# A change to a kernel

A Trainium2 kernel in raw Bass. Each change is traced through the code before it is run; then its result is given, and at the end why.

## The inputs

From the reference program:

~~~python
D_MODEL = 1024
BATCH = 1
SEQ = 2048
DEPTH = 2
DEC_BATCH = 8
DEC_SEQ = 8
PAST_LEN = 16384
PAGE_SIZE = 128
N_EVEN = (DEPTH + 1) // 2
N_ODD = DEPTH // 2
RET_HEADS = 4
RET_DK = 64
RET_DV = 128
RET_CHUNK = 64
RET_ROPE_BASE = 10000.0
RET_Q = RET_HEADS * RET_DK
RET_V = RET_HEADS * RET_DV
RWKV_HEADS = 8
RWKV_N = 64
RWKV_W = RWKV_HEADS * RWKV_N
RWKV_LORA_W = 64
RWKV_LORA_A = 64
RWKV_GN_EPS = 64e-5
SHIFT_W = 3 * RWKV_W + RWKV_LORA_W + RWKV_LORA_A
GDN_HEADS = 8
GDN_DK = 128
GDN_DV = 128
GDN_CONV = 4
GDN_CHUNK = 64
GDN_QK = GDN_HEADS * GDN_DK
GDN_VW = GDN_HEADS * GDN_DV
GDN_QKV = 2 * GDN_QK + GDN_VW
E_IN = 2 * RET_Q + 2 * RET_V + SHIFT_W + RWKV_W
E_MIX = RET_V + RWKV_W
O_IN = GDN_QKV + GDN_VW + 2 * GDN_HEADS
O_MIX = GDN_VW
NORM_EPS = 1e-6
L2_EPS = 1e-12
kernel_name = 'hybrid_retention_rwkv7_gdn_step'
~~~

The reference program's inputs, by name, type and shape:

~~~text
x_prompt: float32 [1, 2048, 1024]
x_sample: float32 [8, 8, 1024]
state_ret: float32 [1, 8, 4, 64, 128]
state_rwkv: float32 [1, 8, 8, 64, 64]
state_shift: float32 [1, 8, 1664]
state_gdn: float32 [1, 8, 8, 128, 128]
state_conv: float32 [1, 8, 3, 3072]
norm_e: float32 [1, 1024]
w_in_e: float32 [1, 1024, 3712]
rwkv_mu: float32 [1, 1664]
rwkv_w0: float32 [1, 512]
rwkv_w2: float32 [1, 64, 512]
rwkv_a0: float32 [1, 512]
rwkv_a2: float32 [1, 64, 512]
rwkv_kk: float32 [1, 512]
rwkv_ka: float32 [1, 512]
rwkv_rk: float32 [1, 8, 64]
rwkv_ln_w: float32 [1, 512]
rwkv_ln_b: float32 [1, 512]
ret_norm_w: float32 [1, 512]
w_out_e: float32 [1, 1024, 1024]
norm_o: float32 [1, 1024]
w_in_o: float32 [1, 1024, 4112]
gdn_conv_w: float32 [1, 4, 3072]
gdn_a_log: float32 [1, 8]
gdn_dt_bias: float32 [1, 8]
gdn_norm_w: float32 [1, 128]
w_out_o: float32 [1, 1024, 1024]
final_norm: float32 [1024]
~~~

## The kernel

This version passes the check below. Parts that the changes do not touch are left out, as marked.

~~~python
import concourse.bass as bass
import numpy as np
from concourse import mybir
from contextlib import ExitStack
F32 = mybir.dt.float32
F32R = mybir.dt.float32r
ALU = mybir.AluOpType
ACT = mybir.ActivationFunctionType
AXX = mybir.AxisListType.X
P = 128
D = 1024
KD = D // P
SEQ, DEC_B, DEC_T = 2048, 8, 8
NS = DEC_B * DEC_T
PT = SEQ // P
NT = PT + 1
# ... lines 17 to 19 left out
RH, RDK, RDV = 4, 64, 128
# ... lines 21 to 24 left out
GH, GD = 8, 128
NQ = 3 * GH
GCONV = 4
FRONT = 8
O_TOK = GH * GD + 2 * GH
PAST = 16384
def new_semaphore(nc, sems, name):
    sems.append(nc.alloc_semaphore(name))
    return sems[-1]
def end_phase(nc, sems):
# ... lines 35 to 57 stand in the diff
    sems = []
    with ctx:
        def sb(n, shape):
            return ctx.enter_context(nc.sbuf_tensor(f"{name}_{n}", shape, F32))
        def sem(n):
# ... lines 63 to 82 stand in the diff
        stat = [sb(f"stat{j}", [P, 4]) for j in range(XB)]
# ... lines 84 to 105 stand in the diff
        s_rr = sem("rstd_row_loaded")
        s_rt = sem("root_taken")
        s_xn = sem("xn_ready")
        s_tr = sem("xn_turned")
        s_xh = sem("xn_rounded")
        s_xs = sem("xn_split")
        s_full = sem("slots_full")
        s_ev = [sem(f"slots_read_by_{e}") for e in ("act", "dve")]
        s_gt = sem("gates_tanh")
        s_tap = sem("convolved")
        s_th = sem("conv_tanh")
        s_silu = sem("conv_activated")
        s_st = [sem(f"stage{j}_stored") for j in range(STAGES)]
        s_id = sem("ident_ready")
        s_eps = sem("eps_ready")
        s_zero = sem("zeros_ready")
        s_zst = sem("zeros_stored")
# ... lines 123 to 133 stand in the diff
            for u in range(n_tok, n_units):
                for b in range(units[u][1] // P):
                    for c in range(NCH):
                        yield u, ("ch", b, c)
# ... lines 138 to 147 stand in the diff
            return int(late) if what[0] == "ch" else n % 2
        READ, counts = {}, [0, 0]
        for n, (u, what) in ORDER:
            e = reader(n, u, what)
            counts[e] += 1
            READ[n] = e, counts[e]
        GATE = {}
        for n, (u, what) in ORDER:
            if what[0] == "tok" and gate_cols(u):
                GATE[n] = len(GATE) + 1
        def parts(u):
            return [(i, PARTS * u + i, slice(i * HK, (i + 1) * HK)) for i in range(PARTS)]
# ... lines 160 to 170 stand in the diff
            nc.gpsimd.memset(zero[:], 0.0).then_inc(s_zero, 1)
            nc.gpsimd.memset(ident[:], 0.0)
            pool.drain()
            nc.gpsimd.affine_select(out=ident[:], in_=ident[:], compare_op=ALU.not_equal, fill=1.0, base=0,
# ... lines 175 to 186 stand in the diff
                load_xt(0)
                sp.dma_start(norm_ch[:], norm_row).then_inc(s_norm, 16)
            else:
                load_x(0)
                sp.dma_start(norm_sb, norm_row).then_inc(s_norm, 16)
            for i, r, ks in parts(0):
# ... lines 193 to 202 stand in the diff
                    sp.wait_ge(s_tr, what[1] + 1)
                    load_x(what[1] + XB)
# ... lines 205 to 213 stand in the diff
                    sp.wait_ge(s_ev[READ[n][0]], READ[n][1])
                    dst = tok_out[what[1] * P:(what[1] + 1) * P, c:c + w]
                else:
                    sp.wait_ge(s_silu if conv else s_tap, n - FIRST_CH + 1)
                    b, at = (c - tok_cols) // P + what[1], what[2] * CHN
                    w = min(w, SEQ + NS - at)
                    dst = ch_out[:, b, FRONT + at:FRONT + at + w]
                sp.dma_start(dst, stage[j][:, 0:w]).then_inc(s_st[j], 16)
                if what[0] != "tok" and what[2] == 0:
                    sp.dma_start(ch_out[:, b, 0:FRONT], zero[:, 0:FRONT]).then_inc(s_zst, 16)
                    sp.dma_start(ch_out[:, b, FRONT + SEQ + NS:], zero[:]).then_inc(s_zst, 16)
            sp.dma_start(rows_p, last_p[:]).then_inc(s_so, 16)
            sp.dma_start(rows_s, halo[:]).then_inc(s_so, 16)
            sp.wait_ge(s_so, 32)
            for j in range(STAGES):
                sp.wait_ge(s_st[j], 16 * len(range(j, len(ORDER), STAGES)))
            sp.wait_ge(s_zst, 32 * ch_blocks)
        def stage_free(eng, n):
            if n >= STAGES:
                eng.wait_ge(s_st[n % STAGES], 16 * (n // STAGES))
        def evacuate(eng, copy, n, u, what):
            w = width(u, what)
            eng.wait_ge(s_full, n + 1)
            stage_free(eng, n)
            copy(stage[n % STAGES][:, 0:w], slot[n % SLOTS][:, 0:w]).then_inc(s_ev[READ[n][0]], 1)
        LASTC = SEQ - (NCH - 1) * CHN
        def by_sequence(ap):
            return ap.rearrange("p (q t) -> p q t", q=DEC_B)
        def conv_width(c):
            return CHN if c < NCH - 1 else LASTC + NS
        @block.scalar
        def _(act):
            def A(o, i, f, **kw):
# ... lines 247 to 256 stand in the diff
                if late:
                    act.wait_ge(s_xn, t + 1)
                else:
                    act.wait_ge(s_tr, t + 1)
                A(xnT_hi[:, :, t * P:(t + 1) * P].bitcast(F32R), xT[t % XB] if late else turned[:], ACT.Copy).then_inc(s_xh, 1)
# ... lines 262 to 279 stand in the diff
                act.wait_ge(s_full, n + 1)
                if c == 0:
                    if block_ < 2:
                        act.wait_ge(s_tr, NT)
                    else:
                        act.wait_ge(s_tap, NCH * (block_ - 1))
                w = min(CHN, SEQ - c * CHN)
                last = A(row[block_ % 2][:, HALO + c * CHN:HALO + c * CHN + w], ps[:, 0:w], ACT.Copy)
                if c == NCH - 1:
                    if block_:
                        act.wait_ge(s_tap, NCH * block_)
                    else:
                        act.wait_ge(s_cw, 32)
                    own = by_sequence(ps[:, w:w + NS])
                    A(x11[:, :, 0:HALO], halo[:, block_], ACT.Copy)
                    A(x11[:, :, HALO:], own, ACT.Copy)
                    A(last_p[:, block_], ps[:, w - HALO:w], ACT.Copy)
                    act.drain()
                    last = A(halo[:, block_], own[:, :, DEC_T - HALO:], ACT.Copy)
                last.then_inc(s_ev[0], 1)
            def conv_tanh(n, c):
                i = n - FIRST_CH
# ... lines 302 to 305 left out
                A(tanh[i % 2][:, 0:w], stage[n % STAGES][:, 0:w], ACT.Tanh, scale=0.5).then_inc(s_th, 1)
            act.wait_ge(s_eps, 1)
            A(stat[0][:, 3:4], eps[:], ACT.Sqrt)
            if late:
                round_x(0)
                round_weights(0)
            else:
                root(0)
                round_weights(0, slice(0, 2))
# ... lines 315 to 321 stand in the diff
                    act.dma_start(xT[what[1] % XB], x_in[:, what[1] + XB]).then_inc(s_xt[what[1] % XB], 16)
                if u == 0 and what[1] + 1 < NT:
                    round_x(what[1] + 1)
                    if not late and what[1] + 2 < NT:
# ... lines 326 to 336 stand in the diff
                    gate(n, u, what[1])
                elif what[0] == "ch" and late:
                    pass
                elif what[0] == "ch":
                    lay_row(n, u, what[1], what[2])
                    if conv and n > FIRST_CH:
                        conv_tanh(n - 1, (n - 1 - FIRST_CH) % NCH)
                elif READ[n][0] == 0 and late:
                    act.wait_ge(s_rs, what[1] + 1)
                    evacuate(act, lambda o, i: A(o, i, ACT.Copy, scale=rstd[:, 0, what[1]:what[1] + 1]), n, u, what)
                elif READ[n][0] == 0:
                    evacuate(act, lambda o, i: A(o, i, ACT.Copy), n, u, what)
            if conv:
                conv_tanh(len(ORDER) - 1, NCH - 1)
        @block.vector
        def _(dve):
# ... lines 353 to 359 stand in the diff
                    dve.wait_ge(s_xt[t % XB], 16 * (t // XB + 1))
                    nc.vector.tensor_tensor(xT[t % XB], xT[t % XB], bc(norm_ch[:], P), ALU.mult).then_inc(s_xn, 1)
                    return
                dve.wait_ge(s_rt, t + 1)
                nc.vector.reciprocal(s[:, 2:3], s[:, 1:2])
                dve.drain()
                stt(xt, xt, s[:, 2:3], norm_sb, ALU.mult, ALU.mult).then_inc(s_xn, 1)
            def take_rstd(t):
                s = stat[t % XB]
                dve.wait_ge(s_rt, t + 1)
                nc.vector.reciprocal(rstd[:, 0, t:t + 1], s[:, 1:2])
                dve.drain()
                nc.vector.tensor_scalar(rstd[:, 1, t:t + 1], rstd[:, 0, t:t + 1], 0.5, None, ALU.mult, ALU.bypass).then_inc(s_rs, 1)
                dve.drain()
            def split_x(t):
                at = slice(t * P, (t + 1) * P)
                dve.wait_ge(s_xh, t + 1)
# ... lines 377 to 392 stand in the diff
                last.then_inc(s_ev[1], 1)
            def lay_row(n, u, b, c):
                i, ps = n - FIRST_CH, slot[n % SLOTS]
                to = row[i // NCH % 2]
                dve.wait_ge(s_full, n + 1)
                w = min(CHN, SEQ - c * CHN)
                last = nc.vector.tensor_tensor(to[:, HALO + c * CHN:HALO + c * CHN + w], ps[:, 0:w],
                                               rstd_row[:, c * CHN:c * CHN + w], ALU.mult)
                if c == NCH - 1:
                    nc.vector.tensor_copy(x11[:, :, 0:HALO], halo[:, i // NCH])
                    last = nc.vector.tensor_tensor(x11[:, :, HALO:], by_sequence(ps[:, w:w + NS]), by_sequence(rstd_row[:, SEQ:SEQ + NS]), ALU.mult)
                    dve.drain()
                    nc.vector.tensor_copy(last_p[:, i // NCH], to[:, SEQ:SEQ + HALO])
                    nc.vector.tensor_copy(halo[:, i // NCH], x11[:, :, DEC_T:])
                last.then_inc(s_ev[1], 1)
                dve.drain()
            def convolve(n, c):
                i = n - FIRST_CH
                b, to = i // NCH, stage[n % STAGES]
                if not late:
                    dve.wait_ge(s_ev[0], READ[n][1])
                stage_free(dve, n)
                for tap in range(taps):
                    k = cw[:, tap, b:b + 1]
                    at = c * CHN + tap
                    w = min(CHN, SEQ - c * CHN)
                    pairs = [(to[:, 0:w], row[b % 2][:, at:at + w])]
                    if c == NCH - 1:
                        pairs.append((by_sequence(to[:, w:w + NS]), x11[:, :, tap:tap + DEC_T]))
                    for o, src in pairs:
                        if tap == 0:
                            last = nc.vector.tensor_scalar(o, src, k, None, ALU.mult, ALU.bypass)
                        else:
                            last = stt(o, src, k, o, ALU.mult, ALU.add)
                    if tap < taps - 1:
                        dve.drain()
                last.then_inc(s_tap, 1)
            def conv_silu(n, c):
                i = n - FIRST_CH
                to = stage[n % STAGES][:, 0:conv_width(c)]
                dve.wait_ge(s_th, i + 1)
                stt(to, tanh[i % 2][:, 0:conv_width(c)], 1.0, to, ALU.add, ALU.mult).then_inc(s_silu, 1)
            if late:
                scale_x(0)
                split_weights(0)
                split_x(0)
                scale_x(1)
            else:
                dve.wait_ge(s_norm, 16)
                scale_x(0)
                split_weights(0, slice(0, 2))
# ... lines 444 to 450 stand in the diff
                    if what[1] + 2 < NT and not late:
# ... lines 452 to 461 stand in the diff
                    gate(n, u, what[1])
                elif what[0] == "ch":
                    if n == FIRST_CH:
                        dve.wait_ge(s_cw, 32)
                        if late:
                            dve.wait_ge(s_rr, 16)
# ... lines 468 to 473 stand in the diff
                    if late:
                        lay_row(n, u, what[1], what[2])
                    convolve(n, what[2])
                    if conv and n > FIRST_CH:
                        conv_silu(n - 1, (n - 1 - FIRST_CH) % NCH)
                elif READ[n][0] == 1 and late:
                    evacuate(dve, lambda o, i: nc.vector.tensor_scalar(o, i, rstd[:, 0, what[1]:what[1] + 1], None, ALU.mult, ALU.bypass), n, u, what)
                elif READ[n][0] == 1:
                    evacuate(dve, nc.vector.tensor_copy, n, u, what)
# ... lines 483 to 485 left out
        def _(pe):
            def transpose_tile(t):
                pe.wait_ge(s_xn, t + 1)
                if t:
                    pe.wait_ge(s_xs, t)
                for k in range(KD):
                    last = nc.tensor.transpose(turned[:, k, :], x_sb[t % XB][:, k * P:(k + 1) * P], ident[:])
                last.then_inc(s_tr, 1)
            def keep_awake(count):
                for _ in range(count):
                    nc.tensor.matmul(slot[SLOTS - 1][:, 0:P], ident[:], ident[:], start=True, stop=True)
            def product(n, u, what):
# ... lines 498 to 522 stand in the diff
                last.then_inc(s_full, 1)
            pe.wait_ge(s_id, 1)
            if late:
                keep_awake(24)
                for n, (u, what) in ORDER:
                    product(n, u, what)
            else:
                keep_awake(14)
                transpose_tile(0)
                keep_awake(10)
# ... lines 533 to 539 left out
def bc(ap, n):
    shape = list(ap.shape)
    return ap.unsqueeze(len(shape)).to_broadcast(shape + [n])
def bc1(ap, n):
    shape = list(ap.shape)
    return ap.unsqueeze(1).to_broadcast([shape[0], n] + shape[1:])
# ... lines 546 to 573 left out
def even_block_tables():
    t = np.arange(Q)
    low = [((t[:, None] // seg == t[None, :] // seg) & (t[:, None] < t[None, :])).astype(np.float32) for seg in (P, DEC_T)]
# ... lines 577 to 580 left out
def seq_table():
    t = np.arange(P)
    return np.stack([t // DEC_T == q for q in range(DEC_B)], 1).astype(np.float32)
def rotary_table():
# ... lines 585 to 587 left out
    pos = np.concatenate([np.arange(SEQ), np.tile(PAST + np.arange(DEC_T), DEC_B), np.zeros(P - NS)]).astype(np.float32)
# ... lines 589 to 594 left out
def mix_even_phase(nc, t_in, out):
    ctx = ExitStack()
    sems = []
    with ctx:
        def sb(n, shape):
            return ctx.enter_context(nc.sbuf_tensor(f"me_{n}", shape, F32))
        def sem(n):
            return new_semaphore(nc, sems, f"me_{n}")
# ... lines 603 to 607 left out
        x_sb = sb("x", [P, D])
        xs = [sb(f"xs{j}", [P, NSH, P]) for j in range(2)]
        w_hi = sb("w_hi", [P, KD, D])
        w_lo = sb("w_lo", [P, KD // 2, D])
# ... lines 612 to 652 left out
        ks = sb("ks", [P, RH, RDK])
# ... lines 654 to 666 left out
        mean, var, root, rstd = st[:, 0:8], st[:, 8:20], st[:, 20:32], st[:, 32:44]
# ... lines 668 to 697 left out
        s_c = [sem(f"constants{j}_loaded") for j in range(3)]
        s_lin = [sem(f"low_rank_channels{j}_loaded") for j in range(2)]
        s_rows = sem("rows_scaled")
        s_w = [sem(f"output_weights{j}_loaded") for j in range(KD)]
        s_wh = sem("output_weights_rounded")
        s_ws = sem("output_weights_split")
        s_wl = [sem(f"output_weights{j}_rest_stored") for j in range(KD)]
        s_ring = [sem(f"ring{j}_loaded") for j in range(2)]
        s_piece = sem("piece_projected")
        s_qk = sem("queries_keys_loaded")
        s_tv = [sem(f"values{j}_loaded") for j in range(2)]
        s_g = sem("gates_loaded")
        s_x = sem("x_loaded")
        s_tab = sem("sample_tables_loaded")
        s_xs = [sem(f"channels{j}_loaded") for j in range(2)]
# ... lines 713 to 728 left out
        s_smr = [sem(f"sample_ret_state{j}_loaded") for j in range(2)]
# ... lines 730 to 749 left out
        def await_(eng, name, n):
            if n >= 0:
                eng.wait_ge(E[name], n + 1)
# ... lines 753 to 757 left out
        STREAMED = (2, 3, 6, 7)
        @block.sync
        def _(sp):
            def load_xs(q):
# ... lines 762 to 767 left out
                sp.dma_start(xs[q % 2][:, 0:NSH - 1, :], t_in["ch_e"][:, 0:NSH - 1, at]).then_inc(s_xs[q % 2], 16)
# ... lines 769 to 773 left out
            def load_tok(m):
# ... lines 775 to 780 left out
                sp.dma_start(tv[m % 2][:], t_in["tok_e"][m * P:(m + 1) * P, W:D]).then_inc(s_tv[m % 2], 16)
            def load_g(n):
                await_(sp, "mixed", n - 1)
                await_(sp, "ret_mixed", n - 1)
                sp.dma_start(g[:], t_in["tok_e"][n * P:(n + 1) * P, D:2 * D]).then_inc(s_g, 16)
            def load_x(t):
                if t:
                    sp.wait_ge(E["h_stored"], 16 * t)
                else:
                    sp.wait_ge(s_ws, 6)
                sp.dma_start(x_sb[:], t_in["x"][t * P:(t + 1) * P, :]).then_inc(s_x, 16)
            def load_ring(r):
                tile, j = r // 4, STREAMED[r % 4]
                if r >= 2:
                    sp.wait_ge(s_piece, (r - 2) // 4 * KD + STREAMED[(r - 2) % 4] + 1)
                if tile == 0:
                    sp.wait_ge(s_wl[j], 16)
                sp.dma_start(ring[r % 2][:], piece(t_in["w_lo"], j)).then_inc(s_ring[r % 2], 16)
            def store_h(p):
                await_(sp, "h_ready", p)
                sp.dma_start(out["h"][p * P:(p + 1) * P, :], x_sb[:]).then_inc(E["h_stored"], 16)
# ... lines 802 to 805 left out
            for p, t, n, m, q in STEPS:
# ... lines 807 to 814 left out
                if m == 0:
                    for j in range(KD):
                        sp.dma_start(raw_w[j], piece(t_in["w_out_e"], j)).then_inc(s_w[j], 16)
                if n == 0:
                    for j in STREAMED:
                        sp.wait_ge(s_ws, j + 1)
                        sp.dma_start(piece(t_in["w_lo"], j), raw_w[j]).then_inc(s_wl[j], 16)
# ... lines 822 to 870 left out
        def _(pool):
# ... lines 872 to 918 left out
            def rotate(m):
# ... lines 920 to 933 left out
                nc.gpsimd.tensor_tensor(o[:, :, :, 1], r[2], r[3], ALU.add).then_inc(E["rt_read"], 1)
            def scale_keys(m):
# ... lines 936 to 940 left out
                mul(ks[:], qk[:, 4:8, :], bc(T("kdec", m), RDK)).then_inc(E["rotated"], 1)
            def ret_by_sequence(h):
# ... lines 943 to 949 left out
                mul(vmr[h], bc1(tv[PT % 2][0:NS, h * RDV:(h + 1) * RDV], 4), bc(seq4[0:NS], RDV)).then_inc(s_mr, 1)
            def values_by_sequence(h):
# ... lines 952 to 956 left out
                mul(val4[h], bc1(tokV[0][0:NS, h, :], 4), bc(seq4[0:NS], WN)).then_inc(s_v4, 1)
            def new_wk_state(b):
                pool.wait_ge(s_ma, b + 1)
                mul(srw[b], srw[b], bc(ex0[:, b, DEC_T:NS + 1:DEC_T], WN)).then_inc(s_mc, 1)
# ... lines 961 to 968 left out
            for p, t, n, m, q in STEPS:
# ... lines 970 to 982 left out
                if t == 0:
                    pool.wait_ge(s_ws, 5)
# ... lines 985 to 1000 left out
        def _(act):
            def A(o, i, f, **kw):
                return nc.scalar.activation(o, i, f, **kw)
            def low_rank_input(q):
                act.wait_ge(s_lin[q % 2], 16 * (q // 2 + 1))
                lin = xs[q % 2][0:64, NSH - 1, :]
                A(lin, lin, ACT.Tanh).then_inc(E["lin_ready"], 1)
# ... lines 1008 to 1015 left out
            def log_decays(m):
                A(th[:, 0], th[:, 0], ACT.Identity, scale=LW_SCALE, bias=fix[:, 16:17]).then_inc(E["lw_ready"], 1)
# ... lines 1018 to 1036 left out
            def squared_keys(m):
                await_(act, "kk_raw", m)
                await_(act, "sums_ready", m - 1)
                A(sq[:], kkr[:], ACT.Square).then_inc(E["squares_ready"], 1)
# ... lines 1041 to 1044 left out
            def squared_outputs(t):
                await_(act, "centered", t)
                A(yq[:], yb[:], ACT.Square).then_inc(E["y_squared"], 1)
# ... lines 1048 to 1051 left out
            def turned_q_k(n):
                await_(act, "qk_turned", n)
                await_(act, "q_scaled", n - 1)
                A(qkT[:], heads(C_, P), ACT.Copy).then_inc(E["qkT_written"], 1)
            def token_major(m):
# ... lines 1057 to 1062 left out
                A(tokV[m % 2][:], heads(D_, WN), ACT.Copy).then_inc(E["tok_written"], 1)
            def outputs_of_retention(n):
                await_(act, "ret_ready", n)
                await_(act, "ret_mixed", n - 1)
                A(osb[:], heads(A_, RDV), ACT.Copy).then_inc(E["o_copied"], 1)
            def turned_mix(t):
                await_(act, "mix_turned", t)
                if t:
                    act.wait_ge(s_piece, t * KD)
                A(mixT[:, 0:4, :].bitcast(F32R), heads(C_, P), ACT.Copy).then_inc(E["mixT_rounded0"], 1)
                A(mixT[:, 4:8, :].bitcast(F32R), heads(D_, P), ACT.Copy).then_inc(E["mixT_rounded1"], 1)
            def round_weights(j):
                act.wait_ge(s_w[j], 16)
                A(piece(w_hi, j).bitcast(F32R), raw_w[j], ACT.Copy).then_inc(s_wh, 1)
            def copy_sums(m):
                await_(act, "pair_sums_ready", m)
                A(head_sums, D_[:, 0:2 * P].rearrange("p (k c) -> p k c", k=2), ACT.Copy).then_inc(E["sums_copied"], 1)
# ... lines 1080 to 1142 left out
        def _(dve):
# ... lines 1144 to 1147 left out
            def stt(o, a, s, b, op0, op1):
                return nc.vector.scalar_tensor_tensor(out=o, in0=a, scalar=s, in1=b, op0=op0, op1=op1)
# ... lines 1150 to 1162 left out
            def raw_keys(m):
                dve.wait_ge(s_xs[m % 2], 16 * (m // 2 + 1))
# ... lines 1165 to 1261 left out
            def sample_state_products():
                nc.vector.memset(KST[:, :, :, NS:P], 0.0)
                dve.wait_ge(s_ks, 1)
                nc.vector.tensor_copy(KST[:, :, :, 0:NS], BX[:].rearrange("p (b w c) -> p b w c", b=4, w=2)).then_inc(s_ksc, 1)
# ... lines 1266 to 1310 left out
            def inverse_roots(t):
                await_(dve, "roots_ready", t)
                await_(dve, "ret_mixed", t - 1)
                nc.vector.reciprocal(rstd, root).then_inc(E["rstd_ready"], 1)
# ... lines 1315 to 1329 left out
            def split_weights(j):
                dve.wait_ge(s_wh, j + 1)
                to = raw_w[j] if j in STREAMED else piece(w_lo, j)
                tt(to.bitcast(F32R), raw_w[j], piece(w_hi, j), SU).then_inc(s_ws, 1)
            def residual(p, half):
                x = x_sb[:, half * 512:(half + 1) * 512]
                dve.wait_ge(s_x, 16 * (p + 1))
                dve.wait_ge(s_piece, p * KD + 4 * half + 4)
# ... lines 1338 to 1346 left out
            def by_sequence(h):
                await_(dve, "y_ready", PT)
                tt(wv4[h], bc1(wv[0:NS, h, :], 4), bc(seq4[0:NS], WN), M).then_inc(s_m, 1)
# ... lines 1350 to 1468 left out
        def _(pe):
# ... lines 1470 to 1541 left out
            def level_X(n, b):
# ... lines 1543 to 1552 left out
                for h in range(H):
# ... lines 1554 to 1557 left out
                    elif b == Q:
                        for k in (0, 2):
                            at, to = quarter(k), quarter(k + 1)
# ... lines 1561 to 1713 left out
            def project(p, part):
                half, first = part // 4, part % 4 * 2
# ... lines 1716 to 1723 left out
                elif p == 0:
                    pe.wait_ge(s_ws, part + 1)
# ... lines 1726 to 1731 left out
            def sample_ret_state(b, r):
# ... lines 1733 to 1736 left out
                for half in range(2):
                    h, p0 = 2 * b + half, 64 * half
                    mm((BY, BX)[r][p0:p0 + 64, :], ks[at, h, :], vmr[h][at].rearrange("p q v -> p (q v)")).then_inc(s_mur, 1)
# ... lines 1740 to 1877 left out
def odd_tables(seg):
    t = np.arange(P)
    _, _, incl = seg_tables(seg)
# ... lines 1881 to 1883 left out
def mix_odd_phase(nc, t_in, out):
    ctx = ExitStack()
    sems = []
    with ctx:
        def sb(n, shape):
            return ctx.enter_context(nc.sbuf_tensor(f"mo_{n}", shape, F32))
        def sem(n):
            return new_semaphore(nc, sems, f"mo_{n}")
# ... lines 1892 to 1894 left out
        w_hi = sb("w_hi", [P, KD, D])
        w_lo = sb("w_lo", [P, KD, D])
# ... lines 1897 to 1968 left out
        s_w = [sem(f"output_weights{k}_loaded") for k in range(KD)]
        s_wh = sem("output_weights_rounded")
        s_ws = sem("output_weights_split")
        s_in = {what: [sem(f"{what}{j}_loaded") for j in range(2)] for what in ("queries", "keys", "values")}
        s_z = [sem(f"gates{j}_loaded") for j in range(2)]
        s_h = [sem(f"h{j}_loaded") for j in range(2)]
# ... lines 1975 to 1993 left out
        s_smp = [sem(f"sample_states{j}_loaded") for j in range(2)]
# ... lines 1995 to 2009 left out
        def await_(eng, name, n):
            if name in FROM_SECOND:
                n -= 1
            if n >= 0:
                eng.wait_ge(E[name], n + 1)
# ... lines 2015 to 2019 left out
        def _(sp):
# ... lines 2021 to 2024 left out
            def load_z(n):
                sp.dma_start(z[n % 2][:], t_in["tok_o"][n * P:(n + 1) * P, 0:D]).then_inc(s_z[n % 2], 16)
# ... lines 2027 to 2031 left out
            def load_sums(m):
                await_(sp, "decay_exp", m - 1)
                row = t_in["cum"][m * H:(m + 1) * H, :].rearrange("h c -> (h c)").unsqueeze(0)
                sp.dma_start(gm[:].rearrange("p h c -> p (h c)"), row.to_broadcast([P, H * P])).then_inc(s_cb, 16)
# ... lines 2036 to 2051 left out
            for k in range(KD):
                sp.dma_start(raw_w[k], t_in["w_out_o"][:, k, :]).then_inc(s_w[k], 16)
            load_z(0)
            for o, p, t, n, m in STEPS:
# ... lines 2056 to 2072 left out
                if t == 0:
                    sp.wait_ge(s_ws, KD)
# ... lines 2075 to 2106 left out
        def _(pool):
# ... lines 2108 to 2111 left out
            def exponents(m):
                await_(pool, "first_T", m - 1)
                pool.wait_ge(s_cb, 16 * m)
                nc.gpsimd.tensor_tensor(gm[:], gm[:], bc(Scales(m).cum, P), ALU.subtract).then_inc(E["sums_subtracted"], 1)
# ... lines 2116 to 2152 left out
        def _(act):
            def A(o, i, f, **kw):
                return nc.scalar.activation(o, i, f, **kw)
# ... lines 2156 to 2164 left out
            def sample_query_products(q):
                await_(act, "mixed", PT - 1)
                act.wait_ge(s_ks, 4 * q + 4)
                A(o1[64:P, 4 * q:4 * q + 4, :], heads(bk[BA[q]], P)[64:P], ACT.Copy).then_inc(s_qc, 1)
# ... lines 2169 to 2181 left out
            def round_weights(k):
                act.wait_ge(s_w[k], 16)
                A(w_hi[:, k, :].bitcast(F32R), raw_w[k], ACT.Copy).then_inc(s_wh, 1)
# ... lines 2185 to 2198 left out
            def square_queries(m):
# ... lines 2200 to 2202 left out
                A(sq[:, 4:8, :], heads(bk[BB[1]], P), ACT.Square).then_inc(E["squares_ready"], 1)
            def square_outputs(t):
# ... lines 2205 to 2207 left out
                A(osq(t)[:], o1[:], ACT.Square).then_inc(E["o_squared"], 1)
# ... lines 2209 to 2218 left out
            def keys(m):
# ... lines 2220 to 2222 left out
                A(sq[:, 12:16, :], heads(bk[BA[1]], P), ACT.Square).then_inc(E["keys_squared"], 1)
# ... lines 2224 to 2227 left out
            def values(m):
# ... lines 2229 to 2231 left out
                A(tokV[m % 2][:, 4:8, :], heads(bk[BA[1]], P), ACT.Copy, scale=0.5).then_inc(E["values_written"], 1)
# ... lines 2233 to 2238 left out
            def final_root(p):
# ... lines 2240 to 2242 left out
                A(fs[:, 1:2], fs[:, 0:1], ACT.Sqrt, scale=1.0 / D, bias=eps[:]).then_inc(E["h_squared"], 1)
# ... lines 2244 to 2261 left out
            for o, p, t, n, m in STEPS:
# ... lines 2263 to 2300 left out
                if m == 0:
                    act.wait_ge(s_ct, 1)
                    A(cumT[:, 0, :], bk[BC[1]][:, 0:P], ACT.Copy)
                    A(cumT[0:NT * H - P, 1, :], bk[BC[1]][0:NT * H - P, P:2 * P], ACT.Copy).then_inc(s_ctw, 1)
# ... lines 2305 to 2316 left out
        def _(dve):
# ... lines 2318 to 2321 left out
            def stt(o, a, s, b, op0, op1):
                return nc.vector.scalar_tensor_tensor(out=o, in0=a, scalar=s, in1=b, op0=op0, op1=op1)
            M, AD, SU = ALU.mult, ALU.add, ALU.subtract
            def right_side(t):
# ... lines 2326 to 2328 left out
                for q in range(2):
                    if t == PT:
                        dve.wait_ge(s_ks, 4 * q + 4)
                    else:
                        await_(dve, f"ks{q}_ready", t)
# ... lines 2334 to 2429 left out
            def final_norm(p):
# ... lines 2431 to 2434 left out
                stt(hj[:], hj[:], fs[:, 2:3], fin[:], M, M).then_inc(E["y_ready"], 1)
# ... lines 2436 to 2491 left out
            def by_sequence(h):
                if h >= 4:
                    dve.wait_ge(s_mu, h - 3)
                tt(Xq[h % 4][0:NS], bc1(Wv[0:NS, h, :], 4), bc(seq4[0:NS], GD), M).then_inc(s_m, 1)
# ... lines 2496 to 2502 left out
            def split_weights(k):
                dve.wait_ge(s_wh, k + 1)
                tt(w_lo[:, k, :].bitcast(F32R), raw_w[k], w_hi[:, k, :], SU).then_inc(s_ws, 1)
# ... lines 2506 to 2528 left out
            tt(gseq[:], bc(gall[:, PT, 1, :], DEC_B), bc1(seqs[:], H), M).then_inc(s_gq, 1)
# ... lines 2530 to 2609 left out
        def _(pe):
# ... lines 2611 to 2620 left out
            def state_products(t):
# ... lines 2622 to 2639 left out
                for which, pair in ((1, BA), (0, BB)):
                    for h in range(H):
                        last_op = mm(head(pair, h), c[:, 8 * which + h, :], S[:, h, :])
                        if which and h % 4 == 3:
                            last_op.then_inc(E[f"ks{h // 4}_ready"], 1)
# ... lines 2645 to 2682 left out
            def level_X(n, b):
# ... lines 2684 to 2692 left out
                for h in range(H):
# ... lines 2694 to 2697 left out
                    elif b == Q:
                        for g in (0, 2):
                            at, to = quarter(g), quarter(g + 1)
# ... lines 2701 to 2730 left out
            def project(p, part):
                q, first = part // 4, part % 4 * 2
                if part == 0:
                    await_(pe, "mixT_written", p)
                    pe.wait_ge(s_ws, KD)
# ... lines 2736 to 2896 left out
def unit_major(w, tok_cols):
    tok, ch = units_of(tok_cols, (w.shape[1] - tok_cols) // P)
    return np.concatenate([k_major(w[:, c:c + n]).reshape(P, -1) for c, n in tok + ch], 1)
def host_layout(a):
    def per_channel(v):
        return v.reshape(-1, P).T
    def row(v):
# ... lines 2904 to 2934 left out
def kernel(**inputs):
# ... lines 2936 to 2939 left out
    t_in = {k[3:]: nc.dram_tensor(k, v.shape, F32, kind="ExternalInput").ap() for k, v in arrays.items()}
    t_in.update({k: nc.dram_tensor(f"scratch_{k}", s, F32, kind="Internal").ap() for k, s in SCRATCH.items()})
# ... lines 2942 to 2958 left out
~~~

## The check

Each version is built for the chip and then run in the instruction-level simulator with its race detector on. The run must end, and the outputs must be finite and agree with the reference within bounds. A version can fail by a data race, a semaphore race, a deadlock, NaN or inf, wrong values, a read of memory that it has not written, or a refusal by the build. The simulator fills memory that was never written with NaN and refuses most reads of bytes that still belong to an earlier tile. The race detector takes semaphore waits and drains, with what follows from them, as order. Queue order serves between TensorE's matmuls and transposes, except in the row-tile case below; on another engine it does not order a compute instruction's write after an earlier compute instruction's read, whatever the distance. It also counts as data races, when nothing orders them, two engines on one PSUM bank and 32-partition quadrant, reads included; two matmuls from different row tiles of one tiling mode into one bank and quadrant; and two Pool instructions in which different Q7 cores both read or both write the same 16 partitions, the cores being counted from each operand's start partition. A wait on an engine's compute instruction covers its earlier compute instructions. Most reads of SBUF or PSUM bytes last written under another tensor's name are refused, padding included.

## Change 1, to the kernel above

~~~diff
--- before.py
+++ after.py
@@ -35,23 +35,24 @@
     nc.all_engine_barrier()
     nc.clear_and_free_semaphores(sems)
     nc.all_engine_barrier()
-U = 256
 XT = NT * P
 NCH = 5
 CHN = 424
 def units_of(tok_cols, ch_blocks):
-    n_tok = tok_cols // U
-    tok = [(i * (tok_cols // n_tok), tok_cols // n_tok) for i in range(n_tok)]
+    n_tok = -(-tok_cols // CHN)
+    wide = 2 * -(-tok_cols // (2 * n_tok))
+    tok = [(i * wide, min(wide, tok_cols - i * wide)) for i in range(n_tok)]
     return tok, [(tok_cols + b * P, min(2, ch_blocks - b) * P) for b in range(0, ch_blocks, 2)]
 def project_phase(nc, name, x, norm_row, w_in, tok_cols, gated, ch_blocks, tok_out, ch_out, taps, mix, by_channel=None):
     tok_units, ch_units = units_of(tok_cols, ch_blocks)
     units = tok_units + ch_units
     n_tok, n_units = len(tok_units), len(units)
     UW = max(n for _, n in units)
+    CW = max(n for _, n in ch_units)
     PARTS = 4
     HK = KD // PARTS
     late = by_channel is not None
-    EARLY, BUFS, RAW, SLOTS, STAGES, XB = 2, 2, 4, 6, 3 if late else 4, 2 if late else 3
+    EARLY, BUFS, SLOTS, STAGES, XB, XS, LAG = 2, 2, 6, 3 if late else 4, 2 if late else 3, 1 if late else 3, 2
     cw_in, old_in, rows_p, rows_s, conv = mix
     HALO = taps - 1
     ctx = ExitStack()
@@ -63,20 +64,27 @@
             return new_semaphore(nc, sems, f"{name}_{n}")
         xnT_hi = sb("xnT_hi", [P, KD, XT])
         xnT_lo = sb("xnT_lo", [P, KD, XT])
-        w_hi = [sb(f"w_hi{j}", [P, KD, UW]) for j in range(BUFS)]
-        w_lo = [sb(f"w_lo{j}", [P, KD, UW]) for j in range(BUFS)]
-        raw = [sb(f"raw{j}", [P, HK, UW]) for j in range(RAW)]
         ROW = HALO + NCH * CHN
-        work = sb("work", [P, 2 * ROW])
-        x_sb = [work[:, j * D:(j + 1) * D] for j in range(XB)]
-        norm_sb = work[:, XB * D:(XB + 1) * D]
+        X_AT = BUFS * 2 * KD * UW
+        ROW_AT = n_tok % BUFS * 2 * KD * UW + 2 * KD * CW
+        AREA = [P, max(X_AT + (XS + (XB if late else 1)) * D, ROW_AT + 2 * ROW)]
+        with nc.sbuf_tensor(f"{name}_rounded", AREA, F32) as rounded:
+            pass
+        area = sb("area", AREA)
+        def k_tile(of, at, n):
+            return of[:, at:at + KD * n].rearrange("p (k n) -> p k n", k=KD)
+        w_hi = [k_tile(rounded, u % BUFS * 2 * KD * UW, n) for u, (_, n) in enumerate(units)]
+        w_lo = [k_tile(rounded, u % BUFS * 2 * KD * UW + KD * n, n) for u, (_, n) in enumerate(units)]
+        raw = [k_tile(area, u % BUFS * 2 * KD * UW + KD * n, n) for u, (_, n) in enumerate(units)]
+        x_sb = [area[:, X_AT + j * D:X_AT + (j + 1) * D] for j in range(XS)]
+        norm_sb = area[:, X_AT + XS * D:X_AT + (XS + 1) * D]
         if late:
-            xT = [work[:, (XB + j) * D:(XB + j + 1) * D].rearrange("p (k c) -> p k c", k=KD) for j in range(XB)]
+            xT = [k_tile(area, X_AT + (XS + j) * D, P) for j in range(XB)]
             norm_ch = sb("norm_ch", [P, KD])
             rstd = sb("rstd", [P, 2, NT])
-            rstd_row = sb("rstd_row", [P, SEQ + NS])
+            rstd_row = area[:, 2 * KD * CW:2 * KD * CW + SEQ + NS]
             x_in, rstd_out = by_channel
-        row = [work[:, j * ROW:(j + 1) * ROW] for j in range(2)]
+        row = [area[:, ROW_AT + j * ROW:ROW_AT + (j + 1) * ROW] for j in range(2)]
         ident = sb("ident", [P, P])
         eps = sb("eps", [P, 1])
         squares = None if late else ctx.enter_context(nc.sbuf_tensor(f"{name}_squares", [P, D], mybir.dt.bfloat16))
@@ -84,22 +92,30 @@
         tail_cols = COLS - SEQ - NS
         zero = sb("zero", [P, tail_cols])
         cw = sb("cw", [P, taps, ch_blocks])
-        halo = sb("halo", [P, ch_blocks, DEC_B, HALO])
-        last_p = sb("last_p", [P, ch_blocks, HALO])
-        x11 = sb("x11", [P, DEC_B, HALO + DEC_T])
+        if late:
+            halo = sb("halo", [P, ch_blocks, DEC_B, HALO])
+            last_p = sb("last_p", [P, ch_blocks, HALO])
+            x11 = sb("x11", [P, DEC_B, HALO + DEC_T])
+        else:
+            at = ROW_AT + 2 * ROW
+            halo = area[:, at:at + ch_blocks * DEC_B * HALO].rearrange("p (c b t) -> p c b t", c=ch_blocks, b=DEC_B)
+            at += ch_blocks * DEC_B * HALO
+            last_p = area[:, at:at + ch_blocks * HALO].rearrange("p (c t) -> p c t", c=ch_blocks)
+            at += ch_blocks * HALO
+            x11 = area[:, at:at + DEC_B * (HALO + DEC_T)].rearrange("p (b t) -> p b t", b=DEC_B)
         stage = [sb(f"stage{j}", [P, CHN]) for j in range(STAGES)]
         slot = [ctx.enter_context(nc.psum_tensor(f"{name}_ps{j}", [P, 512], F32)) for j in range(SLOTS)]
         turned = ctx.enter_context(nc.psum_tensor(f"{name}_turned", [P, KD, P], F32))
         flat = turned[:].rearrange("p k c -> p (k c)")
         squares_to = flat if late else squares[:]
         tanh = [flat[:, j * 512:j * 512 + CHN] for j in range(2)]
-        s_w0 = [sem(f"first_raw{j}_loaded") for j in range(RAW)]
-        s_w = [sem(f"raw{j}_loaded") for j in range(RAW)]
+        s_w0 = [sem(f"first_weights{j}_loaded") for j in range(PARTS)]
+        s_w = [sem(f"weights{j}_loaded") for j in range(PARTS)]
         s_wh = sem("weights_rounded")
         s_ws = sem("weights_split")
         s_norm = sem("norm_loaded")
         s_cw = sem("taps_loaded")
-        s_x = [sem(f"x{j}_loaded") for j in range(XB)]
+        s_x = [sem(f"x{j}_loaded") for j in range(XS)]
         s_xt = [sem(f"x_by_channel{j}_loaded") for j in range(XB)]
         s_rs = sem("rstd_taken")
         s_ro = sem("rstd_stored")
@@ -123,11 +139,10 @@
         s_so = sem("last_rows_stored")
         block = ctx.enter_context(nc.Block())
         def products():
-            lag = 2 if late else 0
-            for t in range(NT + lag):
+            for t in range(NT + LAG):
                 for u in range(EARLY):
-                    if 0 <= t - u * lag < NT:
-                        yield u, ("tok", t - u * lag)
+                    if 0 <= t - u * LAG < NT:
+                        yield u, ("tok", t - u * LAG)
             for u in range(EARLY, n_tok):
                 for t in range(NT):
                     yield u, ("tok", t)
@@ -138,10 +153,11 @@
         ORDER = list(enumerate(products()))
         LAST_OF = {u: n for n, (u, _) in ORDER}
         FIRST_CH = n_tok * NT
-        SPLIT_AT = {LAST_OF[u - BUFS] + 1: u for u in range(BUFS, n_units)}
+        SPLIT_AT = {LAST_OF[u - BUFS] + (2 if u == BUFS else 3): u for u in range(BUFS, n_units)}
         def gate_cols(u):
             c, w = units[u]
-            return min(max(gated[1] - c, 0), w) if c >= gated[0] else 0
+            a, b = max(gated[0] - c, 0), min(gated[1] - c, w)
+            return (a, b) if a < b else None
         def reader(n, u, what):
             if what[0] == "tok" and gate_cols(u):
                 return 1
@@ -160,11 +176,11 @@
         def width(u, what):
             return units[u][1] if what[0] == "tok" else CHN
         def loaded(r):
-            return (s_w0[r], 16) if r < RAW else (s_w[r % RAW], 16 * (r // RAW))
+            return (s_w0[r], 16) if r < PARTS else (s_w[r % PARTS], 16 * (r // PARTS))
         def load_raw(eng, u, i, r):
             c, n = units[u]
             at = KD * c + i * HK * n
-            eng.dma_start(raw[r % RAW][:, :, 0:n], w_in[:, at:at + HK * n].rearrange("p (k n) -> p k n", k=HK)).then_inc(loaded(r)[0], 16)
+            eng.dma_start(raw[u][:, i * HK:(i + 1) * HK, :], w_in[:, at:at + HK * n].rearrange("p (k n) -> p k n", k=HK)).then_inc(loaded(r)[0], 16)
         @block.gpsimd
         def _(pool):
             nc.gpsimd.memset(eps[:], NORM_EPS).then_inc(s_eps, 1)
@@ -175,12 +191,15 @@
                                     pattern=[[-1, P]], channel_multiplier=1).then_inc(s_id, 1)
             for u in range(1, n_units):
                 for i, r, ks in parts(u):
-                    pool.wait_ge(s_ws, r - RAW + 1)
+                    if u < BUFS:
+                        pool.wait_ge(s_ws, i + 1)
+                    elif i == 0:
+                        pool.wait_ge(s_full, LAST_OF[u - BUFS] + 1)
                     load_raw(pool, u, i, r)
         @block.sync
         def _(sp):
             def load_x(t):
-                sp.dma_start(x_sb[t % XB], x[t * P:(t + 1) * P, :]).then_inc(s_x[t % XB], 16)
+                sp.dma_start(x_sb[t % XS], x[t * P:(t + 1) * P, :]).then_inc(s_x[t % XS], 16)
             def load_xt(t):
                 sp.dma_start(xT[t % XB], x_in[:, t]).then_inc(s_xt[t % XB], 16)
             if late:
@@ -193,10 +212,11 @@
                 load_raw(sp, 0, i, r)
             if late:
                 load_xt(1)
-            for t in range(0 if late else 1, XB):
+            for t in range(0 if late else 1, XS):
                 load_x(t)
             sp.dma_start(cw[:] if conv else cw[:, 0, :], cw_in).then_inc(s_cw, 16)
-            sp.dma_start(halo[:], old_in).then_inc(s_cw, 16)
+            if late:
+                sp.dma_start(halo[:], old_in).then_inc(s_cw, 16)
             sp.wait_ge(s_zero, 1)
             for n, (u, what) in ORDER:
                 if u == 0 and what[1] + XB < NT and not late:
@@ -205,9 +225,15 @@
                 if late and u == EARLY and what[1] == 0:
                     sp.wait_ge(s_rs, NT)
                     sp.dma_start(rstd_out.rearrange("t p -> p t"), rstd[:, 0, :], allow_slow_non_contiguous=True).then_inc(s_ro, 16)
-                if late and u == EARLY and what[1] == NT - 1:
+                if not late and u == EARLY and what[1] == 0:
+                    sp.wait_ge(s_xn, NT)
+                    sp.wait_ge(s_tr, NT)
+                    sp.wait_ge(s_full, LAST_OF[EARLY - 1] + 1)
+                    sp.dma_start(halo[:], old_in).then_inc(s_cw, 16)
+                if late and n == FIRST_CH:
                     sp.wait_ge(s_ro, 16)
-                    sp.dma_start(rstd_row[:], rstd_out.rearrange("t p -> (t p)")[0:SEQ + NS].unsqueeze(0).to_broadcast([P, SEQ + NS])).then_inc(s_rr, 16)
+                    sp.wait_ge(s_full, FIRST_CH)
+                    sp.dma_start(rstd_row, rstd_out.rearrange("t p -> (t p)")[0:SEQ + NS].unsqueeze(0).to_broadcast([P, SEQ + NS])).then_inc(s_rr, 16)
                 j = n % STAGES
                 c, w = units[u][0], width(u, what)
                 if what[0] == "tok":
@@ -247,10 +273,10 @@
                 return nc.scalar.activation(o, i, f, **kw)
             def root(t):
                 s = stat[t % XB]
-                act.wait_ge(s_x[t % XB], 16 * (t // XB + 1))
+                act.wait_ge(s_x[t % XS], 16 * (t // XS + 1))
                 if t >= XB:
                     act.wait_ge(s_rs if late else s_xn, t - XB + 1)
-                A(squares_to, x_sb[t % XB], ACT.Square, accum_out=s[:, 0:1])
+                A(squares_to, x_sb[t % XS], ACT.Square, accum_out=s[:, 0:1])
                 act.drain()
                 A(s[:, 1:2], s[:, 0:1], ACT.Sqrt, scale=1.0 / D, bias=eps[:]).then_inc(s_rt, 1)
             def round_x(t):
@@ -262,18 +288,20 @@
             def round_weights(u, which=slice(0, PARTS)):
                 if u >= BUFS:
                     act.wait_ge(s_full, LAST_OF[u - BUFS] + 1)
-                n = units[u][1]
                 for i, r, ks in parts(u)[which]:
                     act.wait_ge(*loaded(r))
-                    A(w_hi[u % BUFS][:, ks, 0:n].bitcast(F32R), raw[r % RAW][:, :, 0:n], ACT.Copy).then_inc(s_wh, 1)
+                    A(w_hi[u][:, ks, :].bitcast(F32R), raw[u][:, ks, :], ACT.Copy).then_inc(s_wh, 1)
             def gate(n, u, t):
-                w, g = units[u][1], gate_cols(u)
+                w, (a, b) = units[u][1], gate_cols(u)
                 act.wait_ge(s_full, n + 1)
                 stage_free(act, n)
+                if late:
+                    act.wait_ge(s_rs, t + 1)
                 to, ps = stage[n % STAGES], slot[n % SLOTS]
-                if g < w:
-                    A(to[:, g:w], ps[:, g:w], ACT.Copy)
-                A(to[:, 0:g], ps[:, 0:g], ACT.Tanh, scale=rstd[:, 1, t:t + 1] if late else 0.5).then_inc(s_gt, 1)
+                for c, e in ((0, a), (b, w)):
+                    if c < e:
+                        A(to[:, c:e], ps[:, c:e], ACT.Copy, scale=rstd[:, 0, t:t + 1] if late else 1.0)
+                A(to[:, a:b], ps[:, a:b], ACT.Tanh, scale=rstd[:, 1, t:t + 1] if late else 0.5).then_inc(s_gt, 1)
             def lay_row(n, u, b, c):
                 i, ps = n - FIRST_CH, slot[n % SLOTS]
                 block_ = i // NCH
@@ -315,7 +343,6 @@
                 round_x(0)
                 round_weights(0, slice(2, PARTS))
                 root(1)
-                round_weights(1)
             for n, (u, what) in ORDER:
                 if late and u == 0 and what[1] + XB < NT:
                     act.wait_ge(s_xs, what[1] + 1)
@@ -326,11 +353,11 @@
                         root(what[1] + 2)
                 if late and u == 0:
                     root(what[1])
-                    if what[1] + XB < NT:
+                    if what[1] + XS < NT:
                         act.wait_ge(s_rt, what[1] + 1)
-                        act.dma_start(x_sb[what[1] % XB], x[(what[1] + XB) * P:(what[1] + XB + 1) * P, :]).then_inc(s_x[what[1] % XB], 16)
-                    if what[1] == 0:
-                        round_weights(1)
+                        act.dma_start(x_sb[what[1] % XS], x[(what[1] + XS) * P:(what[1] + XS + 1) * P, :]).then_inc(s_x[what[1] % XS], 16)
+                if u == 0 and what[1] == 1:
+                    round_weights(1)
                 if n in SPLIT_AT:
                     round_weights(SPLIT_AT[n])
                 if what[0] == "tok" and gate_cols(u):
@@ -353,7 +380,7 @@
             def stt(o, a, s, b, op0, op1):
                 return nc.vector.scalar_tensor_tensor(out=o, in0=a, scalar=s, in1=b, op0=op0, op1=op1)
             def scale_x(t):
-                s, xt = stat[t % XB], x_sb[t % XB]
+                s, xt = stat[t % XB], x_sb[t % XS]
                 if late:
                     if t == 0:
                         dve.wait_ge(s_norm, 16)
@@ -377,16 +404,15 @@
                 nc.vector.tensor_tensor(xnT_lo[:, :, at].bitcast(F32R), xT[t % XB] if late else turned[:], xnT_hi[:, :, at],
                                         ALU.subtract).then_inc(s_xs, 1)
             def split_weights(u, which=slice(0, PARTS)):
-                n = units[u][1]
                 for i, r, ks in parts(u)[which]:
                     dve.wait_ge(s_wh, r + 1)
-                    nc.vector.tensor_tensor(w_lo[u % BUFS][:, ks, 0:n].bitcast(F32R), raw[r % RAW][:, :, 0:n],
-                                            w_hi[u % BUFS][:, ks, 0:n], ALU.subtract).then_inc(s_ws, 1)
+                    nc.vector.tensor_tensor(w_lo[u][:, ks, :].bitcast(F32R), raw[u][:, ks, :], w_hi[u][:, ks, :],
+                                            ALU.subtract).then_inc(s_ws, 1)
             def gate(n, u, t):
-                g = gate_cols(u)
+                a, b = gate_cols(u)
                 dve.wait_ge(s_gt, GATE[n])
-                to = stage[n % STAGES][:, 0:g]
-                last = stt(to, to, 1.0, slot[n % SLOTS][:, 0:g], ALU.add, ALU.mult)
+                to = stage[n % STAGES][:, a:b]
+                last = stt(to, to, 1.0, slot[n % SLOTS][:, a:b], ALU.add, ALU.mult)
                 if late:
                     dve.drain()
                     last = nc.vector.tensor_scalar(to, to, rstd[:, 0, t:t + 1], None, ALU.mult, ALU.bypass)
@@ -444,7 +470,6 @@
                 split_x(0)
                 split_weights(0, slice(2, PARTS))
                 scale_x(1)
-                split_weights(1)
             for n, (u, what) in ORDER:
                 if u == 0 and what[1] + 1 < NT:
                     split_x(what[1] + 1)
@@ -452,10 +477,10 @@
                         scale_x(what[1] + 2)
                 if late and u == 0:
                     take_rstd(what[1])
-                    if what[1] == 0:
-                        split_weights(1)
                 if late and u == 0 and what[1] + 2 < NT:
                     scale_x(what[1] + 2)
+                if u == 0 and what[1] == 1:
+                    split_weights(1)
                 if n in SPLIT_AT:
                     split_weights(SPLIT_AT[n])
                 if what[0] == "tok" and gate_cols(u):
@@ -468,6 +493,7 @@
                         if taps == 2:
                             nc.vector.tensor_scalar(cw[:, 1, :], cw[:, 0, :], -1.0, 1.0, ALU.mult, ALU.add)
                         dve.wait_ge(s_rt if late else s_tr, NT)
+                        dve.wait_ge(s_full, FIRST_CH)
                         for j in range(2):
                             nc.vector.memset(row[j][:, 0:HALO], 0.0)
                         dve.drain()
@@ -498,25 +524,20 @@
                 out = slot[n % SLOTS][:, 0:width(u, what)]
                 if n >= SLOTS:
                     pe.wait_ge(s_ev[READ[n - SLOTS][0]], READ[n - SLOTS][1])
-                if late:
-                    pe.wait_ge(s_wh, PARTS * (u + 1))
-                    if what[0] == "tok":
-                        pe.wait_ge(s_xh, what[1] + 1)
-                else:
-                    pe.wait_ge(s_ws, PARTS * (u + 1))
-                    if what[0] == "tok":
-                        pe.wait_ge(s_xs, what[1] + 1)
+                first = what[1] == 0 and (what[0] == "tok" or what[2] == 0)
+                if what[0] == "tok":
+                    pe.wait_ge(s_xh, what[1] + 1)
                 for i, (xs, ws) in enumerate(((xnT_hi, w_hi), (xnT_hi, w_lo), (xnT_lo, w_hi))):
-                    if late and i == 1:
-                        pe.wait_ge(s_ws, PARTS * (u + 1))
-                    if late and i == 2:
+                    if i == 2:
                         pe.wait_ge(s_xs, what[1] + 1 if what[0] == "tok" else NT)
                     for k in range(KD):
+                        if first and i < 2 and k % HK == 0:
+                            pe.wait_ge(s_ws if i else s_wh, PARTS * u + k // HK + 1)
                         if what[0] == "tok":
                             left = xs[:, k, what[1] * P:(what[1] + 1) * P]
-                            right = ws[u % BUFS][:, k, 0:units[u][1]]
+                            right = ws[u][:, k, :]
                         else:
-                            left = ws[u % BUFS][:, k, what[1] * P:(what[1] + 1) * P]
+                            left = ws[u][:, k, what[1] * P:(what[1] + 1) * P]
                             right = xs[:, k, what[2] * CHN:(what[2] + 1) * CHN]
                         last = nc.tensor.matmul(out, left.bitcast(F32R), right.bitcast(F32R),
                                                 start=(i == 0 and k == 0), stop=(i == 2 and k == KD - 1))
~~~

### Trace

1. Hunks in order.
- `units_of`: token units up to 424 wide.
- The sizes add XS, LAG and CW; RAW goes.
- SBUF: `rounded` is opened and closed, then `area` opened. `w_hi`/`w_lo` view `rounded`; `raw`, `x_sb`, `xT`, `row`, `rstd_row` and the non-late `halo`, `last_p`, `x11` view `area`.
- Semaphores `s_w0`, `s_w` are per part; `s_x` has XS members.
- `products()` lags in both phases; `SPLIT_AT` moves; `gate_cols` returns a range.
- From unit 2 on, Pool's raw loads wait on `s_full` instead of `s_ws`. SP's halo and `rstd_row` loads move later.
- ACT and DVE: `XS` indexing, unit 1 split at tile 1, gate ranges, one more wait before the row memset.
- PE: weight waits only at a unit's first product.

2. Shapes. The even phase (late, taps 2) has 2048 token columns: n_tok 5, wide 410, last 408, then 13 blocks. The odd phase has 1040: n_tok 3, 348, 348, 344, then 24 blocks. A product is at most 424 fp32, within one 2 KiB bank.

3. Even `area`: buffers 0..6560 and 6560..13120, `x_sb` 13120..14144, `xT` 14144..16192. ROW_AT = 6560+4096 = 10656, rows to 14898. `rstd_row` is 4096..6208. AREA is 16192 floats. Odd: X_AT 11136, `x_sb` to 14208, `norm_sb` to 15232; rows 9664..13910, halo to 14486, `last_p` to 14558, `x11` to 14646. All fit in AREA.

4. Space, even: xnT 139264 B + area 64768 + stages 5088 = 209120. Small tensors (ident 512, halo 416, x11 288, rstd 136, cw 104 and others) bring about 210740, plus `zero`, whose width is left out. Odd: 139264 + 60928 + 6784 + squares 2048, near 210200 with small ones. Against about 208 KiB, the printed part fits.

5. Names. DMA writes `raw[u]` under `area`, ACT and DVE read it there, and DVE then writes `w_lo[u]` on the same bytes under `rounded`, where PE reads it. `stt`-like in-place overlap is exact here: `raw[u][:, ks, :]` and `w_lo[u][:, ks, :]` have the same offsets. Each read finds its own name, given both tensors start at one address.

6. Do rows overwrite live data? Row bytes cover the tail of token buffer 1 and `x_sb`, and in the even phase part of `xT`. DVE has `dve.wait_ge(s_full, FIRST_CH)` and `s_rt`/`s_tr` NT; ACT in `lay_row` waits `s_full` n+1 and `s_tr`. All token products are over. `rstd_row` waits `s_full` FIRST_CH, and channel units in buffer 0 end at 4096. Closed.

7. Odd halo lies over `x_sb[2]` and `norm_sb`. SP waits `s_xn` NT, `s_tr` NT and `s_full` 34 before the load, and writers of `x11` and `last_p` first pass `s_cw` 32. SP stops before store 34 only, so product 33 is not blocked by it. Closed.

8. Late XS = 1: tile 1 is fetched after `act.wait_ge(s_rt, what[1] + 1)`, and `root(1)` waits `s_x[0]` 32. Middle trip t=8 waits 144 and has nine loads. Closed. Gates, even unit 2 (820..1230): a=204, b=410; ACT copies 0..204 before the Tanh that raises `s_gt`, and DVE waits for it.

9. PE waits. Product 3 (unit 1, tile 0) waits `s_wh` 5..8 and `s_ws` 5..8; later products of a unit follow in PE order. Product i=0 needs only `xnT_hi`, with `s_xh`. Closed.

10. Now the raw loads. Removed: `pool.wait_ge(s_ws, r - RAW + 1)`, which held load r until r−4 was split. New: `elif i == 0: pool.wait_ge(s_full, LAST_OF[u - BUFS] + 1)`. The order with LAG 2 is n=0,1 unit 0; n=2,3 units 0,1; ... n=30 unit 0 tile 16; n=31, 32, 33 unit 1 tiles 14, 15, 16. So LAST_OF[0]=30, LAST_OF[1]=33. Buffer reuse is safe: unit 0's products are done at 31, unit 1's at 34.

11. Is semaphore reuse safe as well? Part 0 of every unit after 0 increments `s_w[0]`: unit 1 to 16, unit 2 to 32, unit 3 to 48. Unit 2 is issued at `s_full` 31, after product 3, which needed unit 1 split, so ACT's wait for 16 has passed. Unit 3 is issued at `s_full` 34. Must ACT's wait for 32 have passed by then?

12. ACT makes that wait in `round_weights(2)`, at `SPLIT_AT` = 30+2 = 32, ahead of its handling of n=32. Product 33 needs `s_xh`, `s_xs` 17 and the slot of product 27 read (SLOTS 6). The reader of 27 signals before either engine reaches iteration 32. Product 33 uses unit 1's weights. Nothing in `s_full` 34 follows from unit 2's load or from ACT's wait, and Pool waits on no DMA semaphore between the two.

13. Thus unit 2's and unit 3's part-0 DMAs may both be in flight on `s_w[0]`, and `s_w[0] >= 32` can be met by a mix of their increments. The Trainium skill's DMA page warns of just this: sixteen engines finish independently, and two in-flight DMAs on one semaphore let a wait pass early; the same queue does not order completion. Parts 1 to 3 have it too, in both phases.

14. Other units: unit 4 is issued at `s_full` 51, and product 50 needs 44 evacuated, past the split at 36. Unit 7 at 95 needs 88 read, past the split at 87. These close; only units 2 and 3 are exposed, since LAST_OF[1] is just three products past LAST_OF[0].

15. Weighing. Buffer hazards, names, space and progress close on the printed lines. The `s_w` overlap is a missing order on every schedule, even if in time the first load normally lands well before the second is issued, so values would probably be right. The forecast is a semaphore race report, the remaining doubt being whether the detector orders two DMAs of one Pool queue.

Verdict before the run: it fails with a semaphore race (chance of passing: 32 in 100).

### Result

The version failed with a semaphore race.

~~~text
SemaphoreRace: Pool (I-73) increments semaphore 104:pe_weights0_loaded from 32 to 48 and is not ordered after Activation (I-731)'s wait for it >= 32, which can be met by Pool (I-68) (incremented it to 32) and also by this update: on hardware the wait may pass after either.
~~~

## Trying a fix

Steps 11 to 13 found it. Pool's I-68 and I-73 are the part-0 loads of units 2 and 3, raising `pe_weights0_loaded` to 32 and 48; ACT's I-731 waits for 32. A repair must hold each load until ACT has rounded the same part of the preceding unit.

~~~diff
--- before.py
+++ after.py
@@ -196,4 +196,5 @@
                     elif i == 0:
                         pool.wait_ge(s_full, LAST_OF[u - BUFS] + 1)
+                    pool.wait_ge(s_wh, r - PARTS + 1)
                     load_raw(pool, u, i, r)
         @block.sync
~~~

Load r now follows ACT's rounding of part r−4, hence, from unit 2 on, its wait on the same semaphore. For unit 3, part 0 this is `s_wh` 9, raised at iteration 32 from unit 2's already issued load; nothing before it needs unit 3, so no cycle forms. Buffer waits stay, and space is unchanged. The remaining risk is a fault in later phases or left-out lines that the first report hid, which weighs less than the closed chain. Chance of passing: 82 in 100.

The patched version passed the check.

The pass bears out the forecast: the patch cures the fault for all four parts in both phases, though the patched version was not run on a chip. Before unit 1's loads the added `s_wh` wait is redundant behind `s_ws`. What is given up is the overlap of a unit 3 load with the wait for the same part of unit 2. A second set of weight semaphores in `loaded(r)`, chosen by unit parity, would likely keep it; that was not run. So holding each load until the rounding is one repair, not one that every repair must make, as the text before the patch has it.

## Why change 1 failed

The deciding rule is in the message and on the Trainium skill's DMA page: with two DMAs in flight on one semaphore, the later one's early engine completions can fill the count. Before the change `pool.wait_ge(s_ws, r - RAW + 1)` asked that the part four loads back be split, hence rounded, hence waited for. On a chip Activation could round bytes of unit 2 that have not landed. Such wrong output was not run.

The trace in hindsight. Steps 10 to 13 decided it, and they hold. The result settles step 15's doubt for these two DMAs of one Pool queue: the detector does not order their increments of the one semaphore. The message names part 0 of the `pe` phase; parts 1 to 3 and the other phase, named in step 13, follow from the same code but were not reported. Step 15's remark on timing and values is a guess, not run. Step 4's total rests on the unprinted width of `zero`; the patched version, with the same allocations, shows that it fits. The trace named no second fault, and the patched version showed none.

To carry over. When a change swaps a DMA issuer's wait on the consumer of the previous load for a buffer-free wait, check for each pair of successive loads on one semaphore that the new wait implies either that the earlier load's waiter has passed or that the increments which that waiter counts have all arrived, most of all where two interleaved units end close together.
